# A change to a kernel

A Trainium2 kernel in Tile for eight cores. Each change is traced through the code before it is run; then its result is given, and at the end why.

## The inputs

From the reference program:

~~~python
D_MODEL = 2048
BATCH = 1
SEQ = 256
DEPTH = 2
RET_HEAD_DIM = 256
RET_HEADS = (D_MODEL // 2) // RET_HEAD_DIM
RET_WIDTH = RET_HEADS * RET_HEAD_DIM
RET_CHUNK = 128
POOL_WINDOWS = (2, 4, 8, 16)
POOL_WIDTH = D_MODEL - RET_WIDTH
POOL_GROUP = POOL_WIDTH // len(POOL_WINDOWS)
EVEN_IN = 4 * RET_WIDTH + POOL_WIDTH
ATTN_HEAD_DIM = 64
ATTN_Q_HEADS = D_MODEL // ATTN_HEAD_DIM
ATTN_KV_HEADS = ATTN_Q_HEADS // 8
ATTN_GROUP = ATTN_Q_HEADS // ATTN_KV_HEADS
ATTN_Q_WIDTH = ATTN_Q_HEADS * ATTN_HEAD_DIM
ATTN_KV_WIDTH = ATTN_KV_HEADS * ATTN_HEAD_DIM
ODD_IN = ATTN_Q_WIDTH + 2 * ATTN_KV_WIDTH
WINDOW = 128
ATTN_BLOCK = 128
D_FF = 5632
CONV_WIDTH = 3
N_EVEN = (DEPTH + 1) // 2
N_ODD = DEPTH // 2
DEEPNORM_ALPHA = (2 * DEPTH) ** 0.25
DEEPNORM_BETA = (8 * DEPTH) ** -0.25
LN_EPS = 1e-5
kernel_name = 'hybrid_retention_pool_swa_sink_convffn'
_drawn_inputs = setup_float32
def setup_float32(seed: int = 0) -> dict:
    key = jax.random.key(0)
    ks = jax.random.split(key, 16)
    def nrm(k, shape, scale):
        return jax.random.normal(k, shape, jnp.float32) * scale
    return {
        'x': nrm(ks[0], (BATCH, SEQ, D_MODEL), 1.0),
        'ln_gain': 1.0 + nrm(ks[1], (DEPTH, 2, D_MODEL), 0.02),
        'ln_bias': nrm(ks[2], (DEPTH, 2, D_MODEL), 0.02),
        'even_w_in': nrm(ks[3], (N_EVEN, D_MODEL, EVEN_IN), D_MODEL ** -0.5),
        'pool_w': nrm(ks[4], (N_EVEN, len(POOL_WINDOWS), POOL_GROUP, POOL_GROUP), POOL_GROUP ** -0.5),
        'pool_scale': 1.0 + nrm(ks[5], (N_EVEN, POOL_WIDTH), 0.1),
        'even_w_out': nrm(ks[6], (N_EVEN, D_MODEL, D_MODEL), DEEPNORM_BETA * D_MODEL ** -0.5),
        'attn_w_qkv': nrm(ks[7], (N_ODD, D_MODEL, ODD_IN), D_MODEL ** -0.5),
        'attn_b_qkv': nrm(ks[8], (N_ODD, ODD_IN), 0.02),
        'attn_sinks': nrm(ks[9], (N_ODD, ATTN_Q_HEADS), 0.5),
        'attn_w_out': nrm(ks[10], (N_ODD, ATTN_Q_WIDTH, D_MODEL), DEEPNORM_BETA * ATTN_Q_WIDTH ** -0.5),
        'ffn_w_in': nrm(ks[11], (DEPTH, D_MODEL, 2 * D_FF), D_MODEL ** -0.5),
        'ffn_conv_w': nrm(ks[12], (DEPTH, CONV_WIDTH, 2 * D_FF), CONV_WIDTH ** -0.5),
        'ffn_conv_b': nrm(ks[13], (DEPTH, 2 * D_FF), 0.02),
        'ffn_w_out': nrm(ks[14], (DEPTH, D_FF, D_MODEL), DEEPNORM_BETA * D_FF ** -0.5),
    }
def setup_float32(seed=0):
    import zlib
    import numpy as np
    out = dict(_drawn_inputs(seed))
    spreads = {}
    factors = {'attn_b_qkv': 8.0, 'attn_sinks': 5.103, 'ffn_conv_b': 6.075}
    for name, (base, spread) in spreads.items():
        noise = np.random.default_rng([zlib.crc32(name.encode()), seed]).standard_normal(out[name].shape)
        drawn = base * np.exp(spread * noise) if base else spread * noise
        out[name] = jnp.asarray(drawn.astype(out[name].dtype))
    for name, factor in factors.items():
        out[name] = (out[name] * factor).astype(out[name].dtype)
    return out
def setup_inputs():
    return {k: jnp.asarray(v).astype(jnp.bfloat16) for k, v in setup_float32(0).items()}
~~~

## The kernel

This version passes the check below. Lines that stand in the diff are not repeated here, as marked.

~~~python
import math
import numpy as np
# ... lines 3 to 8 stand in the diff
AF = mybir.ActivationFunctionType
AX = mybir.AxisListType
D = 2048
S = 256
KB = D // 128
ALPHA = float((2 * 2) ** 0.25)
EPS = 1e-5
FF = 5632
FC = FF // 8
NCH = 2
N = S // NCH
ALLC = ("core_a", "core_b", "hbm")
PAIR = ("core_a", "core_b")
def input_shard_spec():
# ... lines 23 to 30 stand in the diff
    }
def _tables():
    j = np.arange(128)[:, None].astype(np.float64)
    i = np.arange(128)[None, :].astype(np.float64)
    dec = np.zeros((4, 128, 256))
    pool = np.zeros((4, 128, 384))
    for h in range(4):
        lg = math.log1p(-(2.0 ** (-5.0 - h)))
        sc = 256.0 ** -0.5
        dec[h, :, :128] = np.where(i >= j, np.exp(lg * np.maximum(i - j, 0)), 0.0) * sc
        dec[h, :, 128:] = np.exp(lg * (128 + i - j)) * sc
        w = (2, 4, 8, 16)[h]
        t = np.arange(256)[None, :]
        s = np.arange(256)[:, None]
        p = ((s <= t) & (s > t - w)) / np.minimum(t + 1, w) - (s == t)
# ... lines 46 to 55 stand in the diff
    nd = np.where((delta >= 0) & (delta < 128), -delta, -1e30)
    return (
# ... lines 58 to 66 stand in the diff
    G = [list(range(8))]
    dec_np, pool_np, slo_np, nd_np, id_np = _tables()
    dec_d = nc.inline_tensor(dec_np, name="dec_t")
    pool_d = nc.inline_tensor(pool_np, name="pool_t")
    slo_d = nc.inline_tensor(slo_np, name="slo_t")
    nd_d = nc.inline_tensor(nd_np, name="nd_t")
    id_d = nc.inline_tensor(id_np, name="id_t")
# ... lines 74 to 85 stand in the diff
    ):
        flight = []
        def ld(out, in_):
            d = nc.sync.dma_start(out=out, in_=in_)
            flight.append(d)
            if len(flight) > 4:
                tc.add_manual_dep(d.ins, flight[-5].ins.name,
                                  mybir.DependencyInfo(mybir.DependencyClass.Sync, mybir.DependencyReason.DATA),
# ... lines 94 to 170 stand in the diff
        qw = ins["attn_w_qkv"]
        for k in range(0, KB, 4):
            ld(out=wq[:, k:k + 4, 0:256], in_=krows(qw[0, k * 128:(k + 4) * 128, bass.ds(pid * 256, 256)]))
            ld(out=wq[:, k:k + 4, 256:320], in_=krows(qw[0, k * 128:(k + 4) * 128, bass.ds(2048 + pair * 64, 64)]))
            ld(out=wq[:, k:k + 4, 384:448], in_=krows(qw[0, k * 128:(k + 4) * 128, bass.ds(2304 + pair * 64, 64)]))
        bq = cp.tile([128, 3], BF, name="bq")
        bqi = ins["attn_b_qkv"]
        ld(out=bq[:, 0:2], in_=bqi[0, bass.ds(pid * 256, 256)].rearrange("(b p) -> p b", p=128))
        for hh in range(2):
            ld(out=bq[hh * 64:hh * 64 + 64, 2:3], in_=bqi[0, bass.ds(2048 + pair * 64, 64)].rearrange("(p i) -> p i", i=1))
        vb = cp.tile([128, 64], BF, name="vb")
# ... lines 182 to 189 stand in the diff
            ld(out=t[:], in_=ins["attn_w_out"][0, k * 128:(k + 1) * 128, :])
            wao.append(t[:])
        ones = cp.tile([128, 128], BF, name="ones")
# ... lines 193 to 199 stand in the diff
        dummy = cp.tile([128, 1], F32, name="dummy")
        hb = ap_.tile([128, 6, 2, 2 + S], BF, name="hb")
# ... lines 202 to 208 stand in the diff
            return pp.tile([128, 512], F32, name="acc")
        def table(func):
            nc.scalar.activation(dummy[:], nhalf[:], func)
# ... lines 212 to 219 stand in the diff
            sems = list(cc.sems)
            nc.vector.memset(nhalf[:], -0.5)
            table(AF.Silu)
            nc.vector.memset(ones[:], 1.0)
            nc.gpsimd.memset(hb[:, :, :, 0:2], 0.0)
            nc.gpsimd.tensor_copy(identf[:], ident[:])
            def xk(c, kb):
# ... lines 227 to 268 stand in the diff
                    nc.tensor.transpose(pt[:, b, :], xo_in[:, c, b * 128:(b + 1) * 128], ident[:])
                nc.vector.tensor_copy(xo[c][:], pt[:, 0:2, :])
            def out_proj(c, ys, ws):
                for g4 in range(4):
                    po = acc()
                    for q in range(4):
                        m = g4 * 4 + q
                        for i, (y, w) in enumerate(zip(ys, ws)):
                            kk = y.shape[0]
                            mm(po[:, q * N:(q + 1) * N], w[0:kk, m * 128:(m + 1) * 128], y,
                               start=(i == 0), stop=(i == len(ys) - 1))
                    eng = nc.vector.tensor_copy if g4 % 2 == 0 else nc.scalar.copy
                    eng(snd[c][:, 2 * g4:2 * g4 + 2, :].rearrange("p a b -> p (a b)"), po[:])
                    yield
            def exchange_ln(si, c):
                s0, s1, s2 = sems[(si * NCH + c) * 3:(si * NCH + c) * 3 + 3]
                inc = cc.remote_dma_broadcast_einops(rs[c][:], snd[c][:], remote_sem=s0,
                                                     rearrange="R p S f -> S p R f")
                cc.wait_inc(s0, inc, acquire=[rs[c][:]])
                yield
                a1 = tp1.tile([128, 4, 2 * N], BF, name="a1")
                nc.vector.tensor_add(a1[:], rs[c][:, 0:4, :], rs[c][:, 4:8, :])
                a2 = tp1.tile([128, 2, 2 * N], BF, name="a2")
                nc.vector.tensor_add(a2[:], a1[:, 0:2, :], a1[:, 2:4, :])
                a3 = tp.tile([128, 2 * N], BF, name="a3")
                nc.vector.tensor_add(a3[:], a2[:, 0, :], a2[:, 1, :])
                z = tp.tile([128, 2, N], BF, name="z")
                nc.vector.scalar_tensor_tensor(z[:].rearrange("p a b -> p (a b)"),
                                               xo[c][:].rearrange("p a b -> p (a b)"), ALPHA, a3[:],
                                               ALU.mult, ALU.add)
                zq = tp.tile([128, 2, N], BF, name="zq")
                nc.scalar.activation(zq[:], z[:], AF.Square)
                pst = pp3.tile([128, 2 * N], F32, name="pst")
                for j, src in enumerate((z, zq)):
# ... lines 303 to 336 stand in the diff
                    cc.wait_inc(s2, inc, acquire=[ag[c][:]])
                else:
                    pt = pp2.tile([128, 4, N], BF, name="tr")
                    for b in range(2):
                        nc.tensor.transpose(pt[:, b, :], xo[c][:, b, :], ident[:])
                    ft = tp.tile([128, 256], BF, name="a3")
                    nc.vector.tensor_copy(ft[:].rearrange("p (a b) -> p a b", a=2), pt[:, 0:2, :])
                    inc = cc.remote_dma_broadcast_einops(rs[c][:], ft[:], remote_sem=s2, repeat="R p f -> S p R f")
                    cc.wait_inc(s2, inc, acquire=[rs[c][:]])
                    nc.sync.dma_start(out=out[0, c * N:(c + 1) * N, :].rearrange("p (r f) -> p r f", r=8), in_=rs[c][:])
                yield
            def run(gen):
                for _ in gen:
                    pass
            def ffn_chunk(l, win, wo, c):
                ya = []
# ... lines 353 to 369 stand in the diff
                    hc = []
                    for b in range(nb):
                        ci = b * 5 + i if i < 5 else 10
                        src = lambda s: hb[:, i, b, c * N + s:c * N + s + N]
                        ws = lambda q: cwf[:, q, ci:ci + 1]
                        t0 = tp.tile([128, N], BF, name=f"cv{b}")
                        nc.scalar.activation(t0[:], ph[:, b * N:(b + 1) * N], AF.Identity, scale=ws(2), bias=ws(3))
                        t1 = tp.tile([128, N], BF, name=f"cw{b}")
                        nc.vector.scalar_tensor_tensor(t1[:], src(1), ws(1), t0[:], ALU.mult, ALU.add)
                        t2 = tp.tile([128, N], BF, name=f"cx{b}")
                        nc.vector.scalar_tensor_tensor(t2[:], src(0), ws(0), t1[:], ALU.mult, ALU.add)
                        hc.append(t2)
                    y = ap_.tile([128, N], BF, name=f"y_{i}")
                    ge = tp.tile([128, N], BF, name="ge")
                    if i < 5:
                        nc.scalar.activation(ge[:], hc[0][:], AF.Gelu)
                        nc.vector.tensor_mul(y[:], ge[:], hc[1][:])
                        ya.append(y[:])
                    else:
                        nc.scalar.activation(ge[0:64, :], hc[0][0:64, :], AF.Gelu)
                        vt = tp.tile([64, N], BF, name="vt")
                        nc.vector.tensor_copy(vt[:], hc[0][64:128, :])
                        nc.vector.tensor_mul(y[0:64, :], ge[0:64, :], vt[:])
                        ya.append(y[0:64, :])
# ... lines 394 to 423 stand in the diff
                nc.vector.bn_aggr(mv[:], bst[:])
                ve = tp.tile([128, 1], F32, name="ve")
# ... lines 426 to 444 stand in the diff
                next(exs[si, c])
            def step(si, c):
# ... lines 447 to 452 stand in the diff
            step(0, 0)
            run(out_proj(1, *y1))
            start(0, 1)
# ... lines 456 to 462 stand in the diff
                            step(si - 1, 1)
                        if c == 1 and n in (1, 3):
                            step(si, 0)
                    start(si, c)
            ffn(0, ffn0, wo0, 1)
            wo1 = load_ffn_out(1)
            table(AF.Exp)
            qa = ap_.tile([128, 2, S], BF, name="qa")
            ka = ap_.tile([128, S], BF, name="ka")
            va_ = ap_.tile([128, NCH, 64], BF, name="va_")
            nc.gpsimd.tensor_scalar(bqf[:, 0:2], bq[:, 0:2], 0.125, None, ALU.mult)
# ... lines 474 to 531 stand in the diff
                    step(1, 1)
            start(2, 0)
            for n, _ in enumerate(attn_chunk(1)):
                if n in (0, 1):
                    step(2, 0)
            table(AF.Gelu)
            start(2, 1)
            step(2, 1)
            ffn(1, ffn1, wo1, 3)
            step(3, 1)
            step(3, 1)
~~~

## The check

Each version is built for the chip and then run in the instruction-level simulator with its race detector on. The run must end, and the outputs must be finite and agree with the reference within bounds. A version can fail by a data race, a semaphore race, a deadlock, NaN or inf, wrong values, a read of memory that it has not written, or a refusal by the build. The simulator fills memory that was never written with NaN and refuses most reads of bytes that still belong to an earlier tile. Tile gives a tile its slot at its first write; tiles of one tag take their slots in the order in which the code first writes them, while other ready work may be reordered; a deadlock over slots is found when the kernel is built. The race detector takes semaphore waits and drains, with what follows from them, as order. Queue order serves between TensorE's matmuls and transposes, except in the row-tile case below; on another engine it does not order a compute instruction's write after an earlier compute instruction's read, whatever the distance. It also counts as data races, when nothing orders them, two engines on one PSUM bank and 32-partition quadrant, reads included; two matmuls from different row tiles of one tiling mode into one bank and quadrant; and two Pool instructions in which different Q7 cores both read or both write the same 16 partitions, the cores being counted from each operand's start partition. A wait on an engine's compute instruction covers its earlier compute instructions. Most reads of SBUF or PSUM bytes last written under another tensor's name are refused, padding included.

## Change 1, to the kernel above

~~~diff
--- before.py
+++ after.py
@@ -3,6 +3,13 @@
 import ml_dtypes
 import concourse.bass as bass
 from concourse import mybir
+from concourse.libnrt import (
+    TRN2_NUM_CORES_PER_NODE,
+    PhysicalAddress,
+    get_dma_mask_from_physical,
+    logical_to_physical_core_id,
+)
+from concourse.kernels.custom_comms.operand import DstId, remote_transfer
 BF = mybir.dt.bfloat16
 F32 = mybir.dt.float32
 ALU = mybir.AluOpType
@@ -23,8 +30,9 @@
     return {
         "ln_gain": (None, None, ALLC),
         "ln_bias": (None, None, ALLC),
-        "pool_w": (None, PAIR, "hbm", None),
-        "pool_scale": (None, PAIR),
+        "even_w_in": (None, "hbm", None),
+        "pool_w": (None, PAIR, None, "hbm"),
+        "pool_scale": (None, ALLC),
         "attn_sinks": (None, ALLC),
         "attn_w_out": (None, ALLC, None),
         "ffn_w_out": (None, ALLC, None),
@@ -46,10 +54,9 @@
         pool[h, :, :256] = p[:128]
         pool[h, :, 256:] = p[128:, 128:]
     slopes = (2.0 ** (-8.0 / 32)) ** np.arange(1, 33)
-    slo = np.zeros((8, 128, 8))
-    slo[:, :, 0:4] = slopes.reshape(8, 1, 4)
-    for r in range(8):
-        slo[r, :, 4 + r % 2] = 1.0
+    slo = np.broadcast_to(slopes.reshape(8, 1, 4), (8, 128, 4)).astype(np.float32)
+    hi = slo.astype(ml_dtypes.bfloat16).astype(np.float32)
+    slo = np.concatenate([hi, slo - hi], axis=2)
     qi = np.arange(128)[:, None]
     kj = np.arange(256)[None, :]
     delta = 128 + qi - kj
@@ -58,9 +65,19 @@
         dec.astype(np.float32),
         pool.astype(ml_dtypes.bfloat16),
         np.ascontiguousarray(slo).astype(np.float32),
-        nd.astype(np.float32),
+        nd.astype(ml_dtypes.bfloat16),
         np.eye(128).astype(ml_dtypes.bfloat16),
     )
+def _pair_plan():
+    plans = []
+    for slot in (0, 1):
+        phys = [logical_to_physical_core_id(lg, slot, trn_type="TRN2") for lg in range(TRN2_NUM_CORES_PER_NODE)]
+        to = {}
+        for lg, ps in enumerate(phys):
+            pd = phys[lg ^ 1]
+            to[ps] = (pd, get_dma_mask_from_physical(ps, pd))
+        plans.append(to)
+    return plans
 def kernel(tc, ins, outs):
     nc = tc.nc
     out = outs[0]
@@ -74,12 +91,12 @@
     ET = mybir.EngineType
     with (
         tc.sbuf_pool(name="const", bufs=1) as cp,
-        tc.sbuf_pool(name="win", bufs=16) as wip,
-        tc.sbuf_pool(name="wout", bufs=9) as wop,
+        tc.sbuf_pool(name="win", bufs=8) as wip,
+        tc.sbuf_pool(name="win2", bufs=4) as wip2,
+        tc.sbuf_pool(name="wout", bufs=8) as wop,
         tc.sbuf_pool(name="act", bufs=1) as ap_,
         tc.sbuf_pool(name="tmp", bufs=2) as tp,
         tc.sbuf_pool(name="tmp1", bufs=1) as tp1,
-        tc.sbuf_pool(name="tmp4", bufs=4) as tp4,
         tc.psum_pool(name="ps", bufs=5) as pp,
         tc.psum_pool(name="ps2", bufs=2) as pp2,
         tc.psum_pool(name="ps3", bufs=1) as pp3,
@@ -94,77 +111,78 @@
                                   reason="few loads in flight")
         ident = cp.tile([128, 128], BF, name="ident")
         ld(out=ident[:], in_=id_d[:, :])
-        xin = []
-        for c in range(NCH):
-            t = wop.tile([128, D], BF, name="wout")
-            ld(out=t[:], in_=ins["x"][0, c * N:(c + 1) * N, :])
-            xin.append(t)
         pid = nc.sync.partition_id()
         pair = pid // 2
+        half = pid % 2
+        krows = lambda a: a.rearrange("(k p) c -> p k c", p=128)
+        xin_t = wop.tile([128, D], BF, name="wout")
+        xin = [xin_t[:, c * 1024:(c + 1) * 1024] for c in range(NCH)]
+        for c in range(NCH):
+            ld(out=xin[c], in_=ins["x"][0, c * N:(c + 1) * N, bass.ds(half * 1024, 1024)])
         ewin = ins["even_w_in"]
-        krows = lambda a: a.rearrange("(k p) c -> p k c", p=128)
         win0 = []
-        for k in range(0, KB, 2):
-            t = wip.tile([128, 2, 2 * FC], BF, name="win")
+        for k in range(0, KB // 2, 2):
+            t = wip.tile([128, 4096], BF, name="win")
+            tv = t[:, 0:2560].rearrange("p (k c) -> p k c", k=2)
             rows = slice(k * 128, (k + 2) * 128)
-            for b in range(3):
-                ld(out=t[:, :, b * 256:(b + 1) * 256],
+            for b in range(5):
+                ld(out=tv[:, :, b * 256:(b + 1) * 256],
                    in_=krows(ewin[0, rows, bass.ds(b * 1024 + pair * 256, 256)]))
-            for b in range(2):
-                ld(out=t[:, :, 768 + b * 128:896 + b * 128],
-                   in_=krows(ewin[0, rows, bass.ds(3072 + b * 1024 + pid * 128, 128)]))
-            win0 += [t[:, 0, :], t[:, 1, :]]
+            win0 += [tv[:, 0, :], tv[:, 1, :]]
         dec = cp.tile([128, 256], F32, name="dec")
         ld(out=dec[:], in_=dec_d[bass.ds(pair, 1), :, :].rearrange("o p f -> (o p) f"))
+        pmat = cp.tile([128, 384], BF, name="pmat")
+        ld(out=pmat[:], in_=pool_d[bass.ds(pair, 1), :, :].rearrange("o p f -> (o p) f"))
+        pw = cp.tile([128, 2, 128], BF, name="pw")
+        ld(out=pw[:], in_=krows(ins["pool_w"][0, 0, :, :]))
+        psc_b = cp.tile([128, 1], BF, name="psc_b")
+        ld(out=psc_b[:], in_=ins["pool_scale"][0, :].rearrange("(p b) -> p b", b=1))
+        ewo = ins["even_w_out"]
+        wout0 = []
+        for k in range(2):
+            t = wop.tile([128, D], BF, name="wout")
+            ld(out=t[:], in_=ewo[0, bass.ds(k * 1024 + pid * 128, 128), :])
+            wout0.append(t[:])
+        xo_in = ap_.tile([128, NCH, 256], BF, name="xo_in")
+        ld(out=xo_in[:], in_=ins["x"][0, :, bass.ds(pid * 256, 256)].rearrange("(c p) f -> p c f", p=N))
         slo = cp.tile([128, 8], F32, name="slo")
         ld(out=slo[:], in_=slo_d[bass.ds(pid, 1), :, :].rearrange("o p f -> (o p) f"))
-        pmat = cp.tile([128, 384], BF, name="pmat")
-        ld(out=pmat[:], in_=pool_d[bass.ds(pair, 1), :, :].rearrange("o p f -> (o p) f"))
-        pw = cp.tile([128, 256], BF, name="pw")
-        ld(out=pw[:], in_=ins["pool_w"][0, 0, :, :])
-        psc_b = cp.tile([128, 2], BF, name="psc_b")
-        ld(out=psc_b[:], in_=ins["pool_scale"][0, :].rearrange("(b p) -> p b", p=128))
-        xo_in = ap_.tile([128, NCH, 256], BF, name="xo_in")
-        ld(out=xo_in[:], in_=ins["x"][0, :, bass.ds(pid * 256, 256)].rearrange("(c p) f -> p c f", p=N))
-        ewo = ins["even_w_out"]
-        wout0 = []
-        for k in range(3):
-            t = wop.tile([128, D], BF, name="wout")
-            if k == 0:
-                ld(out=t[:], in_=ewo[0, bass.ds(pid * 128, 128), :])
-            else:
-                ld(out=t[:], in_=ewo[0, bass.ds(1024 + pair * 256 + (k - 1) * 128, 128), :])
-            wout0.append(t)
+        nd = cp.tile([128, 256], BF, name="nd")
+        ld(out=nd[:], in_=nd_d[:, :])
         lng_b = cp.tile([128, 2, 4, 2], BF, name="lng_b")
         for gi, nm in enumerate(("ln_gain", "ln_bias")):
             ld(out=lng_b[:, gi, :, :], in_=ins[nm][:, :, :].rearrange("l s (b p) -> p (l s) b", p=128))
+        def load_conv(l):
+            t = cp.tile([8, FC], BF, name=f"cwr{l}")
+            for b in range(2):
+                ld(out=t[b * 4:b * 4 + 3, :], in_=ins["ffn_conv_w"][l, :, bass.ds(b * FF + pid * FC, FC)])
+                ld(out=t[b * 4 + 3:b * 4 + 4, :], in_=ins["ffn_conv_b"][l:l + 1, bass.ds(b * FF + pid * FC, FC)])
+            return t
         def load_ffn_in(l):
             fw = ins["ffn_w_in"]
+            cwr = load_conv(l)
             win = []
-            for k in range(0, KB, 2):
-                t = wip.tile([128, 2, 2 * FC], BF, name="win")
+            for g in range(3):
+                n = 256 if g < 2 else 192
+                ts = [wip.tile([128, 4096], BF, name="win") if g < 2 else wip2.tile([128, KB * n], BF, name="win2")
+                      for _ in range(2)]
+                tv = [t[:, 0:KB * n].rearrange("p (k c) -> p k c", k=KB) for t in ts]
                 for b in range(2):
-                    ld(out=t[:, :, b * FC:(b + 1) * FC],
-                       in_=krows(fw[l, k * 128:(k + 2) * 128, bass.ds(b * FF + pid * FC, FC)]))
-                win += [t[:, 0, :], t[:, 1, :]]
-            cwb = cp.tile([128, 4, 11], BF, name=f"cwb{l}")
-            cw, cb = ins["ffn_conv_w"], ins["ffn_conv_b"]
-            for b in range(2):
-                for q in range(4):
-                    row = (lambda o, n: cw[l, q, bass.ds(o, n)]) if q < 3 else (lambda o, n: cb[l, bass.ds(o, n)])
-                    ld(out=cwb[:, q, b * 5:b * 5 + 5],
-                       in_=row(b * FF + pid * FC, 640).rearrange("(i p) -> p i", p=128))
-                    ld(out=cwb[b * 64:b * 64 + 64, q, 10:11],
-                       in_=row(b * FF + pid * FC + 640, 64).rearrange("(p i) -> p i", i=1))
-            return win, cwb
+                    for k in range(0, KB, 4):
+                        ld(out=tv[b][:, k:k + 4, :],
+                           in_=krows(fw[l, k * 128:(k + 4) * 128, bass.ds(b * FF + pid * FC + g * 256, n)]))
+                win.append(tv)
+            return win, cwr
         def load_ffn_out(l):
             wo = []
             for k in range(6):
                 n = 128 if k < 5 else 64
                 t = wop.tile([128, D], BF, name="wout")
-                ld(out=t[0:n, :], in_=ins["ffn_w_out"][l, k * 128:k * 128 + n, :])
-                wo.append(t)
-            return [w[:] for w in wo]
+                for h in range(2):
+                    ld(out=t[0:n, h * 1024:(h + 1) * 1024],
+                       in_=ins["ffn_w_out"][l, k * 128:k * 128 + n, h * 1024:(h + 1) * 1024])
+                wo.append(t[0:n, :])
+            return wo
         ffn0 = load_ffn_in(0)
         wo0 = load_ffn_out(0)
         wq = cp.tile([128, KB, 448], BF, name="wq")
@@ -182,8 +200,6 @@
         ld(out=vb[:], in_=bqi[0:1, bass.ds(2304 + pair * 64, 64)].broadcast_to((128, 64)))
         snk_b = cp.tile([128, 4], BF, name="snk_b")
         ld(out=snk_b[:], in_=ins["attn_sinks"][0:1, :].broadcast_to((128, 4)))
-        nd = cp.tile([128, 256], F32, name="nd")
-        ld(out=nd[:], in_=nd_d[:, :])
         wao = []
         for k in range(2):
             t = wop.tile([128, D], BF, name="wout")
@@ -193,7 +209,9 @@
         identf = cp.tile([128, 128], F32, name="identf")
         nhalf = cp.tile([128, 1], F32, name="nhalf")
         lng = cp.tile([128, 2, 4, 2], F32, name="lng")
-        psc = cp.tile([128, 2], F32, name="psc")
+        psc = cp.tile([128, 1], F32, name="psc")
+        nsnk = cp.tile([128, 4], F32, name="nsnk")
+        diag = cp.tile([128, 8, 128], BF, name="diag")
         bqf = cp.tile([128, 3], F32, name="bqf")
         snk = cp.tile([128, 4], F32, name="snk")
         cwf = cp.tile([128, 4, 11], F32, name="cwf")
@@ -202,7 +220,11 @@
         rs = [ap_.tile([128, 8, 2 * N], BF, name=f"rs{c}") for c in range(NCH)]
         ag = [ap_.tile([128, 8, 2 * N], BF, name=f"ag{c}") for c in range(NCH)]
         sr = [ap_.tile([128, 8, 2], F32, name=f"sr{c}") for c in range(NCH)]
-        snd = [ap_.tile([128, 8, 2 * N], BF, name=f"snd{c}") for c in range(NCH)]
+        snd_t = ap_.tile([128, NCH, 8, 2 * N], BF, name="snd")
+        snd = [snd_t[:, c] for c in range(NCH)]
+        PW = 1280
+        psnd = snd_t[:].rearrange("p c r f -> p (c r f)")[:, 0:2 * PW].rearrange("p (c f) -> p c f", c=2)
+        prcv = [ap_.tile([128, PW], BF, name=f"prcv{c}") for c in range(NCH)]
         xo = [ap_.tile([128, 2, N], BF, name=f"xo{c}") for c in range(NCH)]
         mm = nc.tensor.matmul
         def acc():
@@ -212,8 +234,8 @@
         with (
             tc.collective(
                 replica_groups=G,
-                shared_outs=[t[:] for t in rs] + [t[:] for t in ag] + [t[:] for t in sr],
-                sems=4 * NCH * 3,
+                shared_outs=[t[:] for t in rs] + [t[:] for t in ag] + [t[:] for t in sr] + [t[:] for t in prcv],
+                sems=4 * NCH * 3 + NCH,
             ) as cc,
             tc.manual_schedule(engines={ET.PE, ET.DVE, ET.Activation, ET.Pool}),
         ):
@@ -227,42 +249,55 @@
                 return ag[c][:, kb // 2, (kb % 2) * N:(kb % 2 + 1) * N]
             xT = [ag[c][:].rearrange("p r (b n) -> p (r b) n", b=2) for c in range(NCH)]
             for c in range(NCH):
-                for g4 in range(4):
+                for g4 in range(2):
                     pt = pp2.tile([128, 4, N], BF, name="tr")
                     for q in range(4):
                         kb = g4 * 4 + q
                         nc.tensor.transpose(pt[:, q, :], xin[c][:, kb * 128:(kb + 1) * 128], ident[:])
                     eng = nc.vector.tensor_copy if g4 % 2 == 0 else nc.scalar.copy
                     eng(xT[c][:, g4 * 4:g4 * 4 + 4, :], pt[:])
-            pqk = [acc() for _ in range(2)]
-            pv = [acc() for _ in range(NCH)]
-            for k in range(KB):
-                for m in range(4):
-                    for c in range(NCH):
-                        mm(pqk[m // 2][:, (m % 2) * S + c * N:(m % 2) * S + (c + 1) * N],
-                           win0[k][:, m * 128:(m + 1) * 128], xT[c][:, k, :],
-                           start=(k == 0 and m % 2 == 0 and c == 0), stop=(k == KB - 1), skip_group_check=True)
+            pqk = [acc() for _ in range(NCH)]
+            pvg = [acc() for _ in range(NCH)]
+            pu = acc()
+            for k in range(KB // 2):
                 for c in range(NCH):
-                    mm(pv[c][:], xT[c][:, k, :], win0[k][:, 512:1024], start=(k == 0), stop=(k == KB - 1))
+                    for m in range(4):
+                        mm(pqk[c][:, m * N:(m + 1) * N], win0[k][:, m * 128:(m + 1) * 128], xT[c][:, k, :],
+                           start=(k == 0 and m == 0), stop=(k == KB // 2 - 1), skip_group_check=True)
+                    mm(pvg[c][:], xT[c][:, k, :], win0[k][:, 512:1024], start=(k == 0), stop=(k == KB // 2 - 1))
+                    mm(pu[:, c * 256:(c + 1) * 256], xT[c][:, k, :], win0[k][:, 1024:1280],
+                       start=(k == 0 and c == 0), stop=(k == KB // 2 - 1), skip_group_check=True)
             ffn1 = load_ffn_in(1)
-            qT = ap_.tile([128, 2, S], BF, name="qT")
-            kT = ap_.tile([128, 2, S], BF, name="kT")
-            nc.vector.tensor_copy(qT[:].rearrange("p a b -> p (a b)"), pqk[0][:])
-            nc.scalar.copy(kT[:].rearrange("p a b -> p (a b)"), pqk[1][:])
-            v_sb, u_sb, sg = [], [], []
+            hs = []
             for c in range(NCH):
-                t = ap_.tile([128, 256], BF, name=f"v{c}")
-                nc.vector.tensor_copy(t[:], pv[c][:, 0:256])
-                v_sb.append(t)
-                t = ap_.tile([128, 128], F32, name=f"sg{c}")
-                nc.scalar.activation(t[:], pv[c][:, 256:384], AF.Silu)
+                nc.scalar.copy(psnd[:, c, 0:512], pqk[c][:])
+                nc.vector.tensor_copy(psnd[:, c, 512:1024], pvg[c][:])
+                nc.scalar.copy(psnd[:, c, 1024:1280], pu[:, c * 256:(c + 1) * 256])
+            plans = _pair_plan()
+            for c in range(NCH):
+                psem = sems[4 * NCH * 3 + c]
+                for arm in tc.SwitchCoreId(
+                    [ET.Pool], n=TRN2_NUM_CORES_PER_NODE if plans[0] == plans[1] else 4 * TRN2_NUM_CORES_PER_NODE
+                ):
+                    pd, mask = plans[arm.node_id_4 & 1][arm.pa.phys]
+                    pa_ = PhysicalAddress.from_phys(pd)
+                    cc.remote_dma_fused([remote_transfer(
+                        dst_ids=[DstId(rid=pa_.rid, pnc=pa_.pnc)], dma_engine_mask=mask,
+                        remote_sem=psem.sem, src=psnd[:, c, :], dst=prcv[c][:])])
+                cc.wait_inc(psem, 16, acquire=[prcv[c][:]])
+            for c in range(NCH):
+                h = prcv[c]
+                nc.vector.tensor_add(h[:], psnd[:, c, :], h[:])
+                hs.append(h)
+            sg = []
+            for c in range(NCH):
+                t = ap_.tile([128, 256], BF, name=f"sg{c}")
+                nc.scalar.activation(t[:], hs[c][:, 768:1024], AF.Silu)
                 sg.append(t)
-                t = ap_.tile([128, 128], BF, name=f"u{c}")
-                nc.scalar.copy(t[:], pv[c][:, 384:512])
-                u_sb.append(t)
             table(AF.Gelu)
             nc.gpsimd.tensor_copy(psc[:], psc_b[:])
-            nc.gpsimd.tensor_copy(lng[:], lng_b[:])
+            own = nc.tensor.partition_id()
+            own = (own % 2) * 128
             def residual_in(c):
                 pt = pp2.tile([128, 4, N], BF, name="tr")
                 for b in range(2):
@@ -303,34 +338,30 @@
                     for b in range(2):
                         mm(pst[:, j:j + 1], src[:, b, :], ones[:, 0:1], start=(b == 0), stop=(b == 1))
                 row = tp.tile([128, 2], F32, name="row")
-                nc.scalar.copy(row[:], pst[:, 0:2])
+                nc.scalar.mul(row[:], pst[:, 0:2], 1.0 / D)
                 inc = cc.remote_dma_broadcast_einops(sr[c][:], row[:], remote_sem=s1, repeat="R p f -> S p R f")
                 cc.wait_inc(s1, inc, acquire=[sr[c][:]])
                 yield
                 sm = tp.tile([128, 2], F32, name="sm")
                 nc.vector.tensor_reduce(sm[:], sr[c][:].rearrange("p r f -> p f r"), AX.X, ALU.add)
-                me = tp.tile([128, 2], F32, name="me")
-                nc.vector.tensor_scalar(me[:], sm[:], 1.0 / D, None, ALU.mult)
                 nv = tp.tile([128, 1], F32, name="nv")
-                nc.vector.scalar_tensor_tensor(nv[:], me[:, 0:1], me[:, 0:1], me[:, 1:2], ALU.mult, ALU.subtract)
+                nc.vector.scalar_tensor_tensor(nv[:], sm[:, 0:1], sm[:, 0:1], sm[:, 1:2], ALU.mult, ALU.subtract)
                 ve = tp.tile([128, 1], F32, name="ve")
                 nc.vector.tensor_scalar(ve[:], nv[:], -1.0, EPS, ALU.mult, ALU.add)
                 rm = tp.tile([128, 2], F32, name="rm")
                 nc.gpsimd.tensor_tensor(rm[:, 0:1], ve[:], nhalf[:], ALU.pow)
-                nc.vector.scalar_tensor_tensor(rm[:, 1:2], me[:, 0:1], -1.0, rm[:, 0:1], ALU.mult, ALU.mult)
+                nc.vector.scalar_tensor_tensor(rm[:, 1:2], sm[:, 0:1], -1.0, rm[:, 0:1], ALU.mult, ALU.mult)
                 pbc = pp3.tile([128, 2 * N], F32, name="pst")
                 for j in range(2):
                     mm(pbc[:, j * N:(j + 1) * N], rm[:, j:j + 1].broadcast_to((128, 128)), identf[:], start=True, stop=True)
                 t1 = tp.tile([128, 2, N], F32, name="t1")
-                for b in range(2):
-                    nc.vector.tensor_mul(t1[:, b, :], z[:, b, :], pbc[:, 0:N])
-                    nc.vector.tensor_add(t1[:, b, :], t1[:, b, :], pbc[:, N:2 * N])
-                    if b == 1:
-                        nc.vector.tensor_scalar(xo[c][:, b, :], t1[:, b, :], lng[:, 0, si, b:b + 1],
-                                                lng[:, 1, si, b:b + 1], ALU.mult, ALU.add)
-                    else:
-                        nc.scalar.activation(xo[c][:, b, :], t1[:, b, :], AF.Identity,
-                                             scale=lng[:, 0, si, b:b + 1], bias=lng[:, 1, si, b:b + 1])
+                bc = lambda j: pbc[:, j * N:(j + 1) * N].rearrange("p (o n) -> p o n", o=1).broadcast_to((128, 2, N))
+                nc.vector.tensor_mul(t1[:], z[:], bc(0))
+                nc.vector.tensor_add(t1[:], t1[:], bc(1))
+                nc.scalar.activation(xo[c][:, 0, :], t1[:, 0, :], AF.Identity,
+                                     scale=lng[:, 0, si, 0:1], bias=lng[:, 1, si, 0:1])
+                nc.vector.tensor_scalar(xo[c][:, 1, :], t1[:, 1, :], lng[:, 0, si, 1:2],
+                                        lng[:, 1, si, 1:2], ALU.mult, ALU.add)
                 if si < 3:
                     inc = cc.remote_dma_broadcast_einops(ag[c][:], xo[c][:].rearrange("p a b -> p (a b)"),
                                                          remote_sem=s2, repeat="R p f -> S p R f")
@@ -353,17 +384,18 @@
                 for i in range(6):
                     ph = acc()
                     if i < 5:
-                        cols = [(i * 128, 0), (FC + i * 128, N)]
-                        for co, po in cols:
+                        co = (i % 2) * 128
+                        for b in range(2):
                             for k in range(KB):
-                                mm(ph[:, po:po + N], win[k][:, co:co + 128], xk(c, k), start=(k == 0), stop=(k == KB - 1))
+                                mm(ph[:, b * N:(b + 1) * N], win[i // 2][b][:, k, co:co + 128], xk(c, k),
+                                   start=(k == 0), stop=(k == KB - 1))
                         nc.scalar.copy(hb[:, i, :, 2 + c * N:2 + (c + 1) * N],
                                        ph[:, 0:2 * N].rearrange("p (a b) -> p a b", a=2))
                         nb = 2
                     else:
                         for k in range(KB):
                             for b in range(2):
-                                mm(ph[b * 64:b * 64 + 64, 0:N], win[k][:, b * FC + 640:b * FC + 704], xk(c, k),
+                                mm(ph[b * 64:b * 64 + 64, 0:N], win[2][b][:, k, 128:192], xk(c, k),
                                    start=(k == 0), stop=(k == KB - 1))
                         nc.scalar.copy(hb[:, i, 0, 2 + c * N:2 + (c + 1) * N], ph[:, 0:N])
                         nb = 1
@@ -394,30 +426,32 @@
                     yield
                 yield from out_proj(c, ya, wo)
             def mixer(c):
+                qT = lambda b, cc_: hs[cc_][:, b * N:(b + 1) * N]
+                kT = lambda b, cc_: hs[cc_][:, 256 + b * N:256 + (b + 1) * N]
                 ps = acc()
                 for j in range(c + 1):
                     for b in range(2):
-                        mm(ps[:, j * N:(j + 1) * N], kT[:, b, j * N:(j + 1) * N], qT[:, b, c * N:(c + 1) * N],
-                           start=(b == 0), stop=(b == 1))
+                        mm(ps[:, j * N:(j + 1) * N], kT(b, j), qT(b, c), start=(b == 0), stop=(b == 1))
                 pq = acc()
-                for j in range(c + 1):
-                    off = 256 if j == 1 else c * 128
-                    mm(pq[:, 0:N], u_sb[j][:], pmat[:, off:off + 128], start=(j == 0), stop=(j == c))
+                for b in range(2):
+                    for j in range(c + 1):
+                        off = 256 if j == 1 else c * 128
+                        mm(pq[:, b * N:(b + 1) * N], hs[j][:, 1024 + b * 128:1152 + b * 128], pmat[:, off:off + 128],
+                           start=(j == 0), stop=(j == c))
                 sT = tp.tile([128, 2, N], BF, name="pT")
                 for j in range(c + 1):
                     dd = dec[:, 0:128] if j == c else dec[:, 128:256]
                     nc.vector.tensor_mul(sT[:, j, :], ps[:, j * N:(j + 1) * N], dd)
-                pl = tp.tile([128, N], BF, name="pl")
-                nc.scalar.copy(pl[:], pq[:, 0:N])
+                pl = tp.tile([128, 2, N], BF, name="yat")
+                nc.scalar.copy(pl[:].rearrange("p a b -> p (a b)"), pq[:, 0:2 * N])
                 py = acc()
                 for j in range(c + 1):
-                    mm(py[:, 0:256], sT[:, j, :], v_sb[j][:], start=(j == 0), stop=(j == c))
+                    mm(py[:, 0:256], sT[:, j, :], hs[j][:, 512:768], start=(j == 0), stop=(j == c))
                 pz = acc()
-                yp = tp.tile([128, 2, N], BF, name="yat")
                 for b in range(2):
-                    mm(pz[:, b * N:(b + 1) * N], pw[:, b * 128:(b + 1) * 128], pl[:], start=True, stop=True)
-                for b in range(2):
-                    nc.scalar.mul(yp[:, b, :], pz[:, b * N:(b + 1) * N], psc[:, b:b + 1])
+                    mm(pz[:, 0:N], pw[:, b, :], pl[:, b, :], start=(b == 0), stop=(b == 1))
+                yp = tp.tile([128, N], BF, name="yp")
+                nc.scalar.mul(yp[:], pz[:, 0:N], psc[:, 0:1])
                 bst = tp.tile([128, 6], F32, name="bst")
                 nc.vector.bn_stats(bst[:], py[:, 0:256])
                 mv = tp.tile([128, 2], F32, name="mv")
@@ -426,19 +460,15 @@
                 nc.vector.tensor_scalar(ve[:], mv[:, 1:2], EPS, None, ALU.add)
                 rr = tp.tile([128, 1], F32, name="rr")
                 nc.gpsimd.tensor_tensor(rr[:], ve[:], nhalf[:, 0:1], ALU.pow)
-                yo = tp.tile([128, 128], F32, name="yo")
-                nc.vector.tensor_scalar(yo[:], py[:, 128:256], slo[:, 5:6], None, ALU.mult)
-                yo2 = tp.tile([128, 128], F32, name="yo2")
-                nc.vector.scalar_tensor_tensor(yo2[:], py[:, 0:128], slo[:, 4:5], yo[:], ALU.mult, ALU.add)
-                yh = tp.tile([128, 128], F32, name="yo")
-                nc.vector.tensor_scalar(yh[:], yo2[:], mv[:, 0:1], rr[:, 0:1], ALU.subtract, ALU.mult)
-                yg = tp.tile([128, 128], BF, name="yg")
-                nc.vector.tensor_mul(yg[:], yh[:], sg[c][:])
+                yc = tp1.tile([128, 256], F32, name="yc")
+                nc.vector.scalar_tensor_tensor(yc[:], py[:, 0:256], mv[:, 0:1], sg[c][:], ALU.subtract, ALU.mult)
+                yg = tp.tile([128, 256], BF, name="yg")
+                nc.vector.tensor_scalar(yg[:], yc[:], rr[:, 0:1], None, ALU.mult)
                 pt = pp2.tile([128, 4, N], BF, name="tr")
-                nc.tensor.transpose(pt[:, 0, :], yg[:], ident[:])
+                nc.tensor.transpose(pt[:, 0, :], yg[:, bass.ds(own, 128)], ident[:])
                 yr = tp.tile([128, N], BF, name="yr")
                 nc.vector.tensor_copy(yr[:], pt[:, 0, :])
-                return [yr[:], yp[:, 0, :], yp[:, 1, :]], [w[:] for w in wout0]
+                return [yr[:], yp[:]], wout0
             exs = {}
             def start(si, c):
                 exs[si, c] = exchange_ln(si, c)
@@ -447,6 +477,7 @@
                 next(exs[si, c])
             run(out_proj(0, *mixer(0)))
             start(0, 0)
+            nc.gpsimd.tensor_copy(lng[:], lng_b[:])
             residual_in(0)
             residual_in(1)
             y1 = mixer(1)
@@ -456,7 +487,15 @@
             step(0, 0)
             step(0, 1)
             def ffn(l, win, wo, si):
-                nc.gpsimd.tensor_copy(cwf[:], win[1][:])
+                pt = pp2.tile([128, 4, N], BF, name="tr")
+                ptf = pt[:].rearrange("p a b -> p (a b)")
+                for i in range(6):
+                    w = 128 if i < 5 else 64
+                    nc.tensor.transpose(ptf[0:w, i * 8:i * 8 + 8], win[1][:, i * 128:i * 128 + w], ident[0:8, 0:8])
+                nc.vector.tensor_copy(cwf[:, :, 0:10].rearrange("p q (b i) -> p i b q", b=2),
+                                      ptf[:, 0:40].rearrange("p (i b q) -> p i b q", i=5, b=2))
+                for b in range(2):
+                    nc.vector.tensor_copy(cwf[b * 64:b * 64 + 64, :, 10], ptf[0:64, 40 + b * 4:44 + b * 4])
                 for c in range(NCH):
                     for n, _ in enumerate(ffn_chunk(l, win[0], wo, c)):
                         if c == 0 and n == 1:
@@ -474,58 +513,77 @@
             nc.gpsimd.tensor_copy(bqf[:, 2:3], bq[:, 2:3])
             nc.gpsimd.tensor_copy(snk[:], snk_b[:])
             nc.gpsimd.tensor_copy(wq[:, :, 320:384], wq[:, :, 256:320])
+            for j in range(8):
+                nc.gpsimd.tensor_scalar(diag[:, j, :], ident[:], slo[:, j:j + 1], None, ALU.mult)
+            nc.gpsimd.tensor_scalar(nsnk[:], snk[:], -1.0, None, ALU.mult)
             def attn_chunk(c):
+                nk = (c + 1) * N
+                k0 = 128 if c == 0 else 0
+                hg = 4 if c == 0 else 2
+                sc = [acc() for _ in range(4 // hg)]
+                pss = [sc[h // hg][:, (h % hg) * nk:(h % hg + 1) * nk] for h in range(4)]
+                for h in range(4):
+                    first = (h == 0) if c == 0 else (h % 2 == 0)
+                    for j in range(2):
+                        mm(pss[h], diag[:, j * 4 + h, :], nd[:, k0:256], start=(first and j == 0), stop=False,
+                           skip_group_check=True)
                 pa = acc()
                 for m in range(3):
                     for k in range(KB):
                         mm(pa[:, m * N:(m + 1) * N], wq[:, k, m * 128:(m + 1) * 128], xk(c, k), start=(k == 0), stop=(k == KB - 1))
-                for k in range(KB):
-                    mm(pa[:, 3 * N:3 * N + 64], xk(c, k), wq[:, k, 384:448], start=(k == 0), stop=(k == KB - 1))
                 for m in range(2):
                     nc.scalar.activation(qa[:, m, c * N:(c + 1) * N], pa[:, m * N:(m + 1) * N], AF.Identity,
                                          scale=0.125, bias=bqf[:, m:m + 1])
                 nc.vector.tensor_scalar(ka[:, c * N:(c + 1) * N], pa[:, 2 * N:3 * N], bqf[:, 2:3], None, ALU.add)
-                nc.vector.tensor_add(va_[:, c, :], pa[:, 3 * N:3 * N + 64], vb[:])
-                nk = (c + 1) * N
-                k0 = 128 if c == 0 else 0
+                pvv = acc()
+                for k in range(KB):
+                    mm(pvv[:, 0:64], xk(c, k), wq[:, k, 384:448], start=(k == 0), stop=(k == KB - 1))
+                nc.vector.tensor_add(va_[:, c, :], pvv[:, 0:64], vb[:])
+                yield
                 mx = tp.tile([128, 4], F32, name="mx")
                 nm = tp.tile([128, 4], F32, name="nm")
                 ls = tp.tile([128, 4], F32, name="ls")
                 es = tp.tile([128, 4], F32, name="es")
                 rd = tp.tile([128, 4], F32, name="rd")
-                pss = []
                 for h in range(4):
                     pb = (h % 2) * 64
-                    ps = acc()
-                    mm(ps[:, 0:nk], qa[pb:pb + 64, h // 2, c * N:(c + 1) * N], ka[pb:pb + 64, 0:nk], start=True, stop=True)
-                    pss.append(ps)
+                    mm(pss[h], qa[pb:pb + 64, h // 2, c * N:(c + 1) * N], ka[pb:pb + 64, 0:nk], start=False, stop=True,
+                       skip_group_check=True)
+                P = tp1.tile([128, 4, 256], BF, name="P")
+                for g in range(0, 4, hg):
+                    nc.vector.tensor_reduce(mx[:, g:g + hg], sc[g // hg][:].rearrange("p (h k) -> p h k", h=hg), AX.X, ALU.max)
+                    nc.vector.scalar_tensor_tensor(nm[:, g:g + hg], mx[:, g:g + hg], -1.0, nsnk[:, g:g + hg], ALU.mult, ALU.min)
+                    for h in range(g, g + hg):
+                        nc.scalar.activation(P[:, h, 0:nk], pss[h], AF.Exp, bias=nm[:, h:h + 1], accum_out=ls[:, h:h + 1])
+                nc.vector.tensor_add(es[:], snk[:], nm[:])
+                nc.scalar.activation(es[:], es[:], AF.Exp)
                 yield
-                sts = []
-                for h in range(4):
-                    st = tp4.tile([128, 256], F32, name="st")
-                    nc.vector.scalar_tensor_tensor(st[:, 0:nk], nd[:, k0:256], slo[:, h:h + 1], pss[h][:, 0:nk], ALU.mult, ALU.add)
-                    nc.vector.tensor_reduce(mx[:, h:h + 1], st[:, 0:nk], AX.X, ALU.max)
-                    nc.vector.tensor_scalar(nm[:, h:h + 1], mx[:, h:h + 1], snk[:, h:h + 1], -1.0, ALU.max, ALU.mult)
-                    nc.scalar.activation(st[:, 0:nk], st[:, 0:nk], AF.Exp, bias=nm[:, h:h + 1], accum_out=ls[:, h:h + 1])
-                    nc.scalar.activation(es[:, h:h + 1], snk[:, h:h + 1], AF.Exp, bias=nm[:, h:h + 1])
-                    sts.append(st)
+                po = acc()
+                ptt = None
+                hp = 4 // (c + 1)
+                for g in range(0, 4, hp):
+                    ptt = pp2.tile([128, 4, N], BF, name="tr")
+                    for h in range(g, g + hp):
+                        for j in range(c + 1):
+                            nc.tensor.transpose(ptt[:, (h - g) * (c + 1) + j, :], P[:, h, j * N:(j + 1) * N], ident[:])
+                    pT = tp.tile([128, 4, N], BF, name="pT4")
+                    for e in range(2):
+                        eng = nc.vector.tensor_copy if e == 0 else nc.scalar.copy
+                        eng(pT[:, 2 * e:2 * e + 2, :], ptt[:, 2 * e:2 * e + 2, :])
+                    for h in range(g, g + hp):
+                        for j in range(c + 1):
+                            mm(po[:, h * 64:(h + 1) * 64], pT[:, (h - g) * (c + 1) + j, :], va_[:, j, :],
+                               start=(j == 0), stop=(j == c))
                 nc.vector.tensor_add(rd[:], ls[:], es[:])
                 nc.vector.reciprocal(rd[:], rd[:])
-                yield
+                yt = tp.tile([128, 4, 64], BF, name="yg")
+                nc.vector.tensor_mul(yt[:], po[:, 0:256].rearrange("p (h d) -> p h d", h=4),
+                                     rd[:].rearrange("p (h o) -> p h o", o=1).broadcast_to((128, 4, 64)))
+                ptt = pp2.tile([128, 4, N], BF, name="tr")
+                for m in range(2):
+                    nc.tensor.transpose(ptt[:, m, :], yt[:].rearrange("p h d -> p (h d)")[:, m * 128:(m + 1) * 128], ident[:])
                 yat = tp.tile([128, 2, N], BF, name="yat")
-                for h in range(4):
-                    pb_ = tp.tile([128, 256], BF, name="pb_")
-                    nc.vector.tensor_scalar(pb_[:, 0:nk], sts[h][:, 0:nk], rd[:, h:h + 1], None, ALU.mult)
-                    pt = pp2.tile([128, 4, N], BF, name="tr")
-                    for j in range(c + 1):
-                        nc.tensor.transpose(pt[:, j, :], pb_[:, j * N:(j + 1) * N], ident[:])
-                    pT = tp.tile([128, 2, N], BF, name="pT")
-                    nc.scalar.copy(pT[:, 0:c + 1, :], pt[:, 0:c + 1, :])
-                    po = acc()
-                    pb = (h % 2) * 64
-                    for j in range(c + 1):
-                        mm(po[pb:pb + 64, 0:N], va_[:, j, :], pT[:, j, :], start=(j == 0), stop=(j == c))
-                    nc.scalar.copy(yat[pb:pb + 64, h // 2, :], po[pb:pb + 64, 0:N])
+                nc.vector.tensor_copy(yat[:], ptt[:, 0:2, :])
                 yield from out_proj(c, [yat[:, 0, :], yat[:, 1, :]], wao)
             for n, _ in enumerate(attn_chunk(0)):
                 if n in (0, 1):
~~~

### Trace

1. Hunks in order.
 - Imports; shard spec (`even_w_in` rows over hbm, `pool_w` columns over hbm, `pool_scale` over all cores).
 - `slo` becomes hi/lo slope pairs, `nd` becomes bf16; `_pair_plan`.
 - Pools: `win` 8, new `win2` 4, `wout` 8, `tmp4` gone.
 - Loads: half of x, 4 `win0` tiles of 5 blocks, two `wout0`, `cwr`, FFN weights in column groups.
 - New `nsnk`, `diag`; `snd` as one tile with view `psnd`; `prcv`; two more semaphores.
 - First projection over half of K, then a pair exchange into `hs`.
 - LayerNorm: scaled `row`, broadcast multiplies.
 - FFN weight indexing; mixer on `hs` with `own`; `lng` copy moved; conv constants by PE transposes.
 - Attention: slope bias by matmul into shared score banks, probabilities batched.

2. Shards and projection. `even_w_in` is [1,1024,5120] per core and x columns begin at `half * 1024`, so both halves of K agree. Blocks b=0..4 start at `b * 1024 + pair * 256`: q, k, v, gate, pool. `pool_w` is [256,128], and `krows` gives [128,2,128]. Pool columns pair*256+half*128 equal pid*128, matching `wout0[1]` at 1024+pid*128 and the 128-wide `pool_scale`. `own` = (pid%2)*128 picks the matching retention columns for rows pid*128. Indices agree.

3. Slots. `win`: 4 for `win0`, 4 for `ffn0`, then 4 for `ffn1` once the `win0` matmuls end. `win2`: 2+2 of 4. `wout`: xin 1, `wout0` 2, `wo0` 6 make 9 for 8, so the sixth `wo0` tile waits for the xin transposes, which need only early loads. `wao` waits for `out_proj(1)`, whose weights came earlier; `wo1` takes `wo0` slots after `ffn(0)`. No cycle shows.

4. Space in bytes per partition, padded to 32. const about 23,776; win 65,536; win2 24,576; wout 32,768; act 42,432; tmp 2×8,096=16,192; tmp1 6,144. The sum is about 211,424. The Trainium skill gives about 208 KiB usable, 212,992 bytes; it fits by about 1.5 KiB. The removed tiles (16 `win`, 4 `st`, `qT`, `kT` and others) put the earlier version near 211.4 KB too.

5. First projection in PSUM. Five `acc` banks: `pqk` 2, `pvg` 2, `pu` 1. `pqk[c]` starts only at k=0, m=0, so m=1..3 find clear bits and overwrite at k=0, then add through k=7. `pu` with c=1 does the same. All contractions use 128 rows. The copies to `psnd` have ACT and DVE on different banks. No conflict.

6. Pair exchange. `psnd[:, c, :]` is elements c*1280 to c*1280+1280 of `snd_t`; `snd[0]` is 0 to 2047. Can `out_proj(0)` overwrite bytes that the pair's DMA still reads? Waiting on `psem` proves the peer's data came, not that this core's send ended. Tile tracks the DMA's read of `snd_t` and must make the later writer wait; the body of `remote_dma_fused` is not printed, so this stays a modest risk. `wait_inc(psem, 16, acquire=[prcv[c][:]])` orders the in-place add.

7. Mixer. `hs` columns: 0:256 q, 256:512 k, 512:768 v, 768:1024 gate, 1024:1280 pool; every read fits. `pq` runs b=0 to its end before b=1 clears bits, and clearing leaves data intact. `pz` adds both halves of the contraction. `yc` has one PSUM tensor input. Values agree algebraically.

8. LayerNorm. `row` is already divided by D, so `sm` holds the mean and mean square; nv=mean²−E, ve=var+EPS. The broadcast of `pbc` reads one PSUM tensor beside SBUF `z`. The `lng` copy precedes its first use in the third stage. Sound.

9. Conv constants. Transposes [8,w] to [w,8] fill `ptf` columns i*8, and row b*4+q matches `(i b q)`. Columns 40:48 are written on partitions 0:64, and the last copies read just 0:64. Weight groups: i=4 uses g=2 at 0:128, i=5 at 128:192, and 512+192=704. Correct.

10. Attention bias. c=0: one bank `sc[0]`, four heads of 128 columns, start only on h=0, j=0. c=1: two banks, two heads of 256 columns each, start on h=0 and h=2. Bits are clear at each j=0 and added to at j=1. `nd` entries 0 to −127 are exact in bf16, and −1e30 times a slope stays finite. These matmuls contract over 128 rows.

11. Scores. The added matmul is `mm(pss[h], qa[pb:pb + 64, h // 2, ...], ka[pb:pb + 64, 0:nk], start=False, ...)` with `pb = (h % 2) * 64`. Trip h=0: operand partitions 0–63, the row tile at 0, output `sc[0]` columns 0:128 on all 128 partitions. Trip h=1: partitions 64–127, the row tile at 64, output `sc[0]` columns 128:256, same bank, same four quadrants. h=2 and h=3 repeat it. For c=1, h=0 and h=1 share `sc[0]`, h=2 and h=3 share `sc[1]`.

12. Does anything order h=0 before h=1? They are adjacent on TensorE with nothing between, and Tile gives TensorE pairs queue order only. The Trainium skill's PSUM page says different row tiles may not access one bank at the same time, raising a collision or silently wrong sums; disjoint columns do not help. The check excepts row tiles from TensorE queue order. The removed code took `ps = acc()` per head, so neighbouring row tiles hit different banks; that separation is gone. The suspicion holds, on every core and schedule.

13. Remaining places. `nm` = min(−mx, −sink) is the right bound. `po` heads run one after another with 128-row contractions. `yt` reads one PSUM input. `P` for c=0 is written and read over 0:128 of each head. Nothing else breaks.

14. Ranking: step 11's conflict is certain at the first `attn_chunk(0)`; the risk in step 6 comes earlier but is only possible, and of the same class. The forecast is that the race detector will report two matmuls from different row tiles in one PSUM bank and quadrant.

Verdict before the run: it fails with a data race (chance of passing: 5 in 100).

### Result

The version failed with a data race.

~~~text
concourse.bass_interp.WorkerRaceCondition: Worker process crashed during simulation: 1 (exit code 1), 3 (exit code 1), 4 (exit code 1)
Worker 1 raised bass_rust.PsumBankConflict: PSUM bank conflict (core 0): PE WRITE(acc_1851) and the earlier PE WRITE(acc_1851) both use PSUM bank 0, partitions 0-31, and nothing orders them: the earlier instruction is PE instruction #1750 and engine PE is only synchronized with PE instructions through #1740. PSUM collision: two Tensor Engine matmuls from different row tiles (stationary operands at SBUF partitions 0 and 64, tiling mode 64x128) write the same PSUM bank quadrant (partitions 0-127 and 0-127) without ordering. The PE array runs different row tiles of one tiling mode concurrently; o [cut]
Prior Instruction I-1954 :  PE Matmult out=[dt.float32@acc_1851_set:[[512, 128], [1, 128]]] in=[dt.bfloat16@ka_1836_set:[[256, 64], [1, 128]], dt.bfloat16@qa_1835_set:[[512, 64], [1, 128]]] start_tensor_calc=False stop_tensor_calc=True tile_size=(64, 128) tile_position=(0, 0) ldweights=False  layer=timed_kernel
Current Instruction I-1955 :  PE Matmult out=[dt.float32@acc_1851_set+128:[[512, 128], [1, 128]]] in=[dt.bfloat16@ka_1836_set+16384:[[256, 64], [1, 128]], dt.bfloat16@qa_1835_set+32768:[[512, 64], [1, 128]]] start_tensor_calc=False stop_tensor_calc=True tile_size=(64, 128) tile_position=(64, 0) ldweights=False  layer=timed_kernel
Prior Instruction Traceback:
File "kernel.py", line 588, in kernel
for n, _ in enumerate(attn_chunk(0)):
File "kernel.py", line 550, in attn_chunk
mm(pss[h], qa[pb:pb + 64, h // 2, c * N:(c + 1) * N], ka[pb:pb + 64, 0:nk], start=False, stop=True,
~~~

## Why change 1 failed

Another version passed the same check. Against the failing version:

~~~diff
--- before.py
+++ after.py
@@ -506,7 +506,8 @@
             ffn(0, ffn0, wo0, 1)
             wo1 = load_ffn_out(1)
             table(AF.Exp)
-            qa = ap_.tile([128, 2, S], BF, name="qa")
+            qa = ap_.tile([128, 4, N], BF, name="qa")
+            nc.gpsimd.memset(qa[:], 0.0)
             ka = ap_.tile([128, S], BF, name="ka")
             va_ = ap_.tile([128, NCH, 64], BF, name="va_")
             nc.gpsimd.tensor_scalar(bqf[:, 0:2], bq[:, 0:2], 0.125, None, ALU.mult)
@@ -531,9 +532,13 @@
                 for m in range(3):
                     for k in range(KB):
                         mm(pa[:, m * N:(m + 1) * N], wq[:, k, m * 128:(m + 1) * 128], xk(c, k), start=(k == 0), stop=(k == KB - 1))
-                for m in range(2):
-                    nc.scalar.activation(qa[:, m, c * N:(c + 1) * N], pa[:, m * N:(m + 1) * N], AF.Identity,
-                                         scale=0.125, bias=bqf[:, m:m + 1])
+                for h in range(4):
+                    pb, m = (h % 2) * 64, h // 2
+                    q_, p_, b_ = qa[pb:pb + 64, h, :], pa[pb:pb + 64, m * N:(m + 1) * N], bqf[pb:pb + 64, m:m + 1]
+                    if h < 2:
+                        nc.scalar.activation(q_, p_, AF.Identity, scale=0.125, bias=b_)
+                    else:
+                        nc.vector.tensor_scalar(q_, p_, 0.125, b_, ALU.mult, ALU.add)
                 nc.vector.tensor_scalar(ka[:, c * N:(c + 1) * N], pa[:, 2 * N:3 * N], bqf[:, 2:3], None, ALU.add)
                 pvv = acc()
                 for k in range(KB):
@@ -546,8 +551,7 @@
                 es = tp.tile([128, 4], F32, name="es")
                 rd = tp.tile([128, 4], F32, name="rd")
                 for h in range(4):
-                    pb = (h % 2) * 64
-                    mm(pss[h], qa[pb:pb + 64, h // 2, c * N:(c + 1) * N], ka[pb:pb + 64, 0:nk], start=False, stop=True,
+                    mm(pss[h], qa[:, h, :], ka[:, 0:nk], start=False, stop=True,
                        skip_group_check=True)
                 P = tp1.tile([128, 4, 256], BF, name="P")
                 for g in range(0, 4, hg):
~~~

The head loop in `attn_chunk` sets `pb = (h % 2) * 64` and issues `mm(pss[h], qa[pb:pb + 64, ...], ka[pb:pb + 64, 0:nk], start=False, stop=True, ...)`. At c=0, `hg = 4`, so all four `pss[h]` are slices of one `acc` bank.

Head 0 (I-1954, tile_position (0, 0)) and head 1 (I-1955, tile_position (64, 0)) are adjacent 64-row matmuls writing columns 0:128 and 128:256 of `acc_1851`, partitions 0-127. The earlier is PE #1750, while PE is synchronized only through #1740.

The deciding rule, in the stated check and on the skill's PSUM page: different row tiles of one tiling mode may not access one bank and quadrant unordered, and TensorE queue order does not cover them. The original kernel ran such row tiles too, but `ps = acc()` gave each head its own bank.

The repair gives `qa` four zeroed head slots, fills only each head's half, and multiplies `qa[:, h, :]` by `ka[:, 0:nk]`. All score matmuls then contract 128 rows from partition 0, one row tile. The zero rows cancel the other half, so values hold. This is a cure.

The hazard is real on trn2: that page measured error 1004 from such row tiles at four or more fp32 columns; here there are 128 (this kernel not run on a chip).

The trace in hindsight. Steps 11 and 12 decided it, naming the pair h=0 and h=1, their bank and the missing order; the message prints those operands. Step 4 recounts to 211,424 bytes against about 212,800, about 1,400 spare, over all the tiles, since the lines left out of the listing stand in the diff. Its figure for the earlier version recounts to 211,392. Step 6 left open whether `out_proj(0)` could overwrite `psnd` during the pair send, resting on an unprinted `remote_dma_fused` body. The failing run stopped without reporting it. The repair leaves those lines alone and passes, so the check accepts them. Step 10's bias matmuls also stay as they were.

To carry over. When a change packs several matmul outputs into one PSUM bank, compare the start partitions and row counts of the operands: matmuls from different row tiles of one tiling mode into one bank and quadrant need an order beyond the TensorE queue, even on disjoint columns.
